# A change to a kernel

A Trainium2 kernel in raw Bass. Each change is traced through the code before it is run; then its result is given, and at the end why.

## The inputs

From the reference program:

~~~python
D_MODEL = 1024
BATCH = 1
SEQ = 1024
DEPTH = 1
GRID_W = 64
CTX_LEN = 256
HEAD_DIM = 64
DIFF_HEADS = 4
DIFF_V_DIM = 2 * HEAD_DIM
GQA_HEADS = 8
GQA_KV_HEADS = 2
MIX_WIDTH = DIFF_HEADS * DIFF_V_DIM + GQA_HEADS * HEAD_DIM
IN_SIZES = (DIFF_HEADS * 2 * HEAD_DIM, DIFF_HEADS * 2 * HEAD_DIM, DIFF_HEADS * DIFF_V_DIM,
            GQA_HEADS * HEAD_DIM, GQA_KV_HEADS * HEAD_DIM, GQA_KV_HEADS * HEAD_DIM)
IN_WIDTH = sum(IN_SIZES)
ROPE_THETA = 10000.0
Q_BLOCK = 128
N_EXPERTS = 64
N_GROUPS = 8
TOPK_GROUPS = 4
TOP_K = 8
EXPERT_DIM = 256
SHARED_DIM = 256
ROUTED_SCALE = 2.5
EXPERT_BLOCK = 256
N_MOD = 6
EPS = 1e-6
kernel_name = "hybrid_diffattn_gqa_moe_dit_block"
_drawn_inputs = setup_inputs
def setup_inputs(seed: int = 0) -> dict:
    key = jax.random.key(seed)
    ks = jax.random.split(key, 32)
    f32 = jnp.float32
    def nrm(k, shape, scale):
        return jax.random.normal(k, shape, f32) * scale
    def gain(k, shape):
        return 1.0 + 0.1 * jax.random.normal(k, shape, f32)
    L, D = DEPTH, D_MODEL
    return {
        "x": nrm(ks[0], (BATCH, SEQ, D), 1.0),
        "c": nrm(ks[1], (BATCH, D), 1.0),
        "ctx": nrm(ks[2], (BATCH, CTX_LEN, D), 1.0),
        "c_ctx": nrm(ks[3], (D,), 1.0),
        "w_mod": nrm(ks[4], (L, D, N_MOD * D), D ** -0.5),
        "b_mod": nrm(ks[5], (L, N_MOD * D), 0.02),
        "g_pre_mix": gain(ks[6], (L, D)),
        "g_post_mix": gain(ks[7], (L, D)),
        "w_in": nrm(ks[8], (L, D, IN_WIDTH), D ** -0.5),
        "q_norm_g": gain(ks[9], (L, HEAD_DIM)),
        "k_norm_g": gain(ks[10], (L, HEAD_DIM)),
        "lambda_q1": nrm(ks[11], (L, HEAD_DIM), 0.1),
        "lambda_k1": nrm(ks[12], (L, HEAD_DIM), 0.1),
        "lambda_q2": nrm(ks[13], (L, HEAD_DIM), 0.1),
        "lambda_k2": nrm(ks[14], (L, HEAD_DIM), 0.1),
        "subln_g": gain(ks[15], (L, DIFF_V_DIM)),
        "w_out": nrm(ks[16], (L, MIX_WIDTH, D), MIX_WIDTH ** -0.5),
        "g_pre_ffn": gain(ks[17], (L, D)),
        "g_post_ffn": gain(ks[18], (L, D)),
        "w_router": nrm(ks[19], (L, D, N_EXPERTS), D ** -0.5),
        "router_bias": nrm(ks[20], (L, N_EXPERTS), 0.01),
        "w_exp_gate": nrm(ks[21], (L, N_EXPERTS, D, EXPERT_DIM), D ** -0.5),
        "w_exp_up": nrm(ks[22], (L, N_EXPERTS, D, EXPERT_DIM), D ** -0.5),
        "w_exp_down": nrm(ks[23], (L, N_EXPERTS, EXPERT_DIM, D), EXPERT_DIM ** -0.5),
        "w_sh_gate": nrm(ks[24], (L, D, SHARED_DIM), D ** -0.5),
        "w_sh_up": nrm(ks[25], (L, D, SHARED_DIM), D ** -0.5),
        "w_sh_down": nrm(ks[26], (L, SHARED_DIM, D), SHARED_DIM ** -0.5),
    }
def setup_inputs(seed=0):
    import zlib
    import numpy as np
    out = dict(_drawn_inputs(seed))
    spreads = {}
    factors = {}
    for name, (base, spread) in spreads.items():
        noise = np.random.default_rng([zlib.crc32(name.encode()), seed]).standard_normal(out[name].shape)
        drawn = base * np.exp(spread * noise) if base else spread * noise
        out[name] = __import__('jax').numpy.asarray(drawn.astype(out[name].dtype))
    for name, factor in factors.items():
        out[name] = (out[name] * factor).astype(out[name].dtype)
    return out
~~~

## The kernel

This version passes the check below. Parts that the changes do not touch are left out, as marked.

~~~python
import math
from contextlib import ExitStack
import numpy as np
import concourse.bass as bass
from concourse import mybir
F32 = mybir.dt.float32
BF16 = mybir.dt.bfloat16
I32 = mybir.dt.int32
U32 = mybir.dt.uint32
ALU = mybir.AluOpType
ACT = mybir.ActivationFunctionType
AX = mybir.AxisListType
P = 128
D = 1024
KD = D // P
SEQ, CTX = 1024, 256
NT, NC = SEQ // P, CTX // P
KT_N = NT + NC
KEYS = SEQ + CTX
HD = 64
DH, GH, GKV = 4, 8, 2
NP = 8
NH = 2 * NP
QKW = 1664
NHEADS = QKW // HD
# ... lines 26 to 34 left out
DIFF_V = 2 * HD
# ... lines 36 to 38 left out
SCALE = HD ** -0.5
# ... lines 40 to 48 left out
def chain(eng, s, start=0):
    n = [0]
    def step(ins):
        n[0] += 1
        ins.then_inc(s, 1)
        eng.wait_ge(s, start + n[0])
    step.n = n
    return step
A1, B1, A1C, B1C, A2, B2, G1, G2 = range(8)
def modulation(b, a, ident, rows, nlam, mhalf, w_in, s_win):
    nc = b.nc
    SL, SW = 2, 512
    NS = 6 * D // SW
    with ExitStack() as ph:
# ... lines 63 to 70 left out
        lamv = b.sb(ph, "lambda_vecs", [P, 4, HD])
        lamj = b.sb(ph, "lambda_prod", [P, 2, HD])
# ... lines 73 to 93 left out
        def _(sp):
# ... lines 95 to 99 left out
            with sp.Fori(1, NS // SL) as i:
                for u in range(SL):
                    sp.wait_ge(s_prod, i * SL + (u - SL + 1))
                    sp.dma_start(ring[:, u], wm[:, :, ds(i * (SL * SW) + u * SW, SW)]).then_inc(s_slab[u], 16)
            sp.dma_start(w_in[:], a["w_in"][0].rearrange("(k p) n -> p k n", p=P)).then_inc(s_win, 16)
        @block.scalar
        def _(act):
            act.dma_start(ident[:], a["k_ident"]).then_inc(s_small, 16)
            act.dma_start(sel[:], a["k_select"]).then_inc(s_small, 16)
            act.dma_start(brow[:], a["b_mod"].broadcast_to([2, 6 * D])).then_inc(s_small, 16)
            for j, g in enumerate(("g_pre_mix", "g_post_mix", "g_pre_ffn", "g_post_ffn")):
                act.dma_start(grow[:, j], a[g].broadcast_to([2, D])).then_inc(s_small, 16)
            for j, v in enumerate(("lambda_q1", "lambda_k1", "lambda_q2", "lambda_k2")):
                act.dma_start(lamv[:, j], a[v].broadcast_to([P, HD])).then_inc(s_small, 16)
# ... lines 114 to 117 left out
            for n in range(1, 16, 2):
                act.wait_ge(s_bc, n + 1)
                r, h = divmod(n, 2)
                act.activation(rows[:, r, h * 512:(h + 1) * 512], ps[:, n % 8], ACT.Copy).then_inc(s_out, 1)
        @block.vector
        def _(dve):
# ... lines 124 to 128 left out
            nc.vector.tensor_tensor(silu[:].rearrange("p k c -> p c k"), sg[:], cs[:], ALU.mult).then_inc(s_silu, 1)
            dve.wait_ge(s_small, NSMALL * 16)
            step(nc.vector.tensor_tensor(lamj[:, 0], lamv[:, 0], lamv[:, 1], ALU.mult))
            step(nc.vector.tensor_tensor(lamj[:, 1], lamv[:, 2], lamv[:, 3], ALU.mult))
            nc.vector.tensor_reduce(lamt[:, 0:2], lamj[:], AX.X, ALU.add).then_inc(s_lam, 1)
# ... lines 134 to 137 left out
            with dve.Fori(0, NS // SL) as i:
                for u in range(SL):
                    dve.wait_ge(s_prod, i * SL + u + 1)
                    at = i * (SL * SW) + u * SW
                    nc.vector.tensor_tensor(mflat[:, ds(at, SW)], ps[0:2, u], brow[:, ds(at, SW)], ALU.add).then_inc(s_row, 1)
            dve.wait_ge(s_row, NS)
            nc.vector.scalar_tensor_tensor(mrow[:, 1], mrow[:, 1], 1.0, grow[:, 0], ALU.add, ALU.mult)
            nc.vector.scalar_tensor_tensor(mrow[:, 4], mrow[:, 4], 1.0, grow[:, 2], ALU.add, ALU.mult)
            nc.vector.tensor_tensor(mrow[:, 2], mrow[:, 2], grow[:, 1], ALU.mult)
            nc.vector.tensor_tensor(mrow[:, 5], mrow[:, 5], grow[:, 3], ALU.mult).then_inc(s_rows, 1)
# ... lines 148 to 152 left out
        def _(pe):
            pe.wait_ge(s_silu, 1)
            with pe.Fori(0, NS // SL) as i:
# ... lines 156 to 161 left out
                    for k in range(KD):
                        last = nc.tensor.matmul(ps[0:2, u], silu[:, k], ring[:, u, k], start=(k == 0), stop=(k == KD - 1))
                    last.then_inc(s_prod, 1)
            pe.wait_ge(s_rows, 1)
            srcs = [(1, 0), (0, 0), (1, 1), (0, 1), (4, 0), (3, 0), (2, 0), (5, 0)]
            for n in range(16):
                r, h = divmod(n, 2)
                src, who = srcs[r]
                if n >= 8:
                    pe.wait_ge(s_out, 8)
                nc.tensor.matmul(ps[:, n % 8], sel[:, who], mrow[:, src, h * 512:(h + 1) * 512],
                                 start=True, stop=True).then_inc(s_bc, 1)
def projections(b, a, ident, rows, mhalf, w_in, s_win, kT, vv, qT_d):
    nc = b.nc
    TURNS = KT_N // 2
    with ExitStack() as ph:
        xt = [b.sb(ph, f"x_tile{u}", [P, D]) for u in range(2)]
        hT = [b.sb(ph, f"hT{u}", [P, KD, P]) for u in range(2)]
        qk = b.sb(ph, "qk_rows", [P, QKW])
        t1 = b.sb(ph, "rope_a", [P, QKW])
        t2 = b.sb(ph, "rope_b", [P, QKW])
        rt = [b.sb(ph, f"rope_table{u}", [P, 2, HD]) for u in range(2)]
        junk = b.sb(ph, "square_out", [P, D], BF16)
        ssq = b.sb(ph, "sum_squares", [P, 2, 2])
        hss = b.sb(ph, "head_squares", [P, 32])
        gq = b.sb(ph, "q_gain", [P, HD])
        gk = b.sb(ph, "k_gain", [P, HD])
        qTs = b.sb(ph, "qT_stage", [P, NP, P])
        psT = b.pb(ph, "ps_transpose", [P, 3, 512])
        psC = b.pb(ph, "ps_chunk", [P, 5, 512])
        s_x = [b.sem(ph, f"x_loaded{u}") for u in range(2)]
        s_rt = [b.sem(ph, f"rope_loaded{u}") for u in range(2)]
        s_gain = b.sem(ph, "gain_loaded")
        s_sq = b.sem(ph, "sum_square")
        s_h = b.sem(ph, "h_ready")
        s_T = b.sem(ph, "group_transposed")
        s_Te = b.sem(ph, "group_out")
        s_ch = b.sem(ph, "chunk_done")
        s_che = b.sem(ph, "chunk_out")
        s_rh = b.sem(ph, "h_rstd")
        s_hv = b.sem(ph, "head_mean_square")
        s_rr = b.sem(ph, "head_rstd")
        s_pool = b.sem(ph, "p_pool")
        s_rope = b.sem(ph, "rope_done")
        s_qd = b.sem(ph, "qT_stored")
        s_dve = b.sem(ph, "p_dve")
        block = ph.enter_context(nc.Block())
# ... lines 209 to 216 stand in the diff
        @block.sync
        def _(sp):
            sp.dma_start(gq[:], a["q_norm_g"].broadcast_to([P, HD])).then_inc(s_gain, 16)
            sp.dma_start(gk[:], a["k_norm_g"].broadcast_to([P, HD])).then_inc(s_gain, 16)
# ... lines 221 to 241 stand in the diff
            def square(i, u):
                act.wait_ge(s_x[u], i * 16 + 16)
                if not (isinstance(i, int) and i + u == 0):
                    act.wait_ge(s_sq, i * 2 + u)
                act.activation(junk[:], xt[u][:], ACT.Square, scale=D ** -0.5, accum_out=ssq[:, u, 0:1]).then_inc(s_sq, 1)
            def out_h(i, u):
# ... lines 248 to 255 stand in the diff
                if c == 1 and u == 0 and not (isinstance(i, int) and i == 0):
                    act.wait_ge(s_rope, i * 2)
                for o, w, kind, at in CH[c][2]:
                    src = psC[:, c, o:o + w]
                    if kind == "gq":
                        src = src.rearrange("p (a j d) -> p a j d", a=2, d=HD)
                        dst = qk[:, at:at + w].rearrange("p (j a d) -> p a j d", a=2, d=HD)
                    elif kind == "qk":
                        dst = qk[:, at:at + w]
# ... lines 265 to 303 stand in the diff
                pool.wait_ge(s_sq, i * 2 + (u + 1))
                nc.gpsimd.tensor_tensor(ssq[:, u, 1:2], ssq[:, u, 0:1], mhalf[:, 16:17], ALU.add).then_inc(s_pool, 1)
                pool.wait_ge(s_pool, own)
                nc.gpsimd.tensor_tensor(ssq[:, u, 1:2], ssq[:, u, 1:2], mhalf[:, 0:1], ALU.pow).then_inc(s_rh, 1)
            def rstd_heads(i, u, own):
                pool.wait_ge(s_hv, i * 2 + (u + 1))
                nc.gpsimd.tensor_tensor(hss[:, 16:26], hss[:, 0:10], mhalf[:, 16:26], ALU.add).then_inc(s_pool, 1)
                pool.wait_ge(s_pool, own)
                nc.gpsimd.tensor_tensor(hss[:, 16:26], hss[:, 16:26], mhalf[:, 0:10], ALU.pow).then_inc(s_rr, 1)
            def turn(i, last):
                rstd_heads(i, 0, i * 4 + 3)
                if not last:
                    rstd_h(i + 1, 0, i * 4 + 4)
                    rstd_h(i + 1, 1, i * 4 + 5)
                rstd_heads(i, 1, i * 4 + (4 if last else 6))
            rstd_h(0, 0, 1)
            rstd_h(0, 1, 2)
            with pool.Fori(0, TURNS - 1) as i:
                turn(i, False)
# ... lines 323 to 329 stand in the diff
                ra, rb = (A1C, B1C) if isinstance(i, int) and i == 0 else (A1, B1)
                step(nc.vector.scalar_tensor_tensor(xt[u][:], xt[u][:], sc, rows[:, ra], ALU.mult, ALU.mult))
# ... lines 332 to 340 stand in the diff
                    step(nc.vector.scalar_tensor_tensor(J, X, 1.0 / HD, X, ALU.mult, ALU.mult))
                    ins = nc.vector.tensor_reduce(hss[:, hs:hs + nh], J, AX.X, ALU.add)
                ins.then_inc(s_hv, 1)
                dve.wait_ge(s_rr, i * 2 + (u + 1))
                for at, nh, gain, hs in normed:
                    X = qk[:, at:at + nh * HD].rearrange("p (h d) -> p h d", d=HD)
                    r = hss[:, 16 + hs:16 + hs + nh]
# ... lines 348 to 365 stand in the diff
                if not last:
# ... lines 367 to 381 stand in the diff
                if isinstance(i, int) and i * NGR + n < 3:
                    return
                pe.wait_ge(s_Te, i * NGR + (n - 2))
            def t_h(i, u):
                pe.wait_ge(s_h, i * 2 + (u + 1))
                for g in range(2):
                    bank_free(i, HG[u] + g)
# ... lines 389 to 397 stand in the diff
                        pe.wait_ge(s_che, i * 10 + (5 * (u - 1) + c + 1))
# ... lines 399 to 423 stand in the diff
    with ExitStack() as ph:
        qT = b.sb(ph, "qT", [P, NP, P])
        pr = b.sb(ph, "probs", [P, 2, KEYS])
        pT = b.sb(ph, "probsT", [P, 2, KT_N, P])
        mx = b.sb(ph, "chunk_max", [P, 4, 4])
        nb = b.sb(ph, "neg_max", [P, 4])
        sm = b.sb(ph, "chunk_sum", [P, 4, 4])
        rs = b.sb(ph, "row_scale", [P, 8])
        o1 = b.sb(ph, "o_first", [P, DIFF_V])
        o2 = b.sb(ph, "o_diff", [P, DIFF_V])
        oj = b.sb(ph, "o_square", [P, DIFF_V])
        ob = b.sb(ph, "o_tile", [P, D])
        sg = b.sb(ph, "sub_gain", [P, DIFF_V])
        psS = b.pb(ph, "ps_scores", [P, 3, 512])
        psP = b.pb(ph, "ps_probsT", [P, 3, 512])
        psO = b.pb(ph, "ps_out", [P, 2, 512])
        s_q = [b.sem(ph, f"qT_loaded{h}") for h in range(2)]
        s_g = b.sem(ph, "sub_gain_loaded")
        s_qk = b.sem(ph, "scores_chunk")
        s_nb = b.sem(ph, "neg_max_ready")
        s_exp = b.sem(ph, "probs_chunk")
        s_tp = b.sem(ph, "probsT_chunk")
        s_pta = b.sem(ph, "probsT_by_act")
        s_ptd = b.sem(ph, "probsT_by_dve")
        s_pv = b.sem(ph, "pv_done")
        s_of = b.sem(ph, "o_bank_read")
        s_ov = b.sem(ph, "o_mean_square")
        s_or = b.sem(ph, "o_rstd")
        s_ob = b.sem(ph, "o_part")
        s_od = b.sem(ph, "o_stored")
        s_obfree = b.sem(ph, "o_tile_free")
        s_carry = b.sem(ph, "a_carry")
        s_dve = b.sem(ph, "a_dve")
        block = ph.enter_context(nc.Block())
        C3 = 3 * NH
        def half(tile, h):
            return qT_d[ds(tile, 1)].rearrange("o p n -> (o p) n")[:, h * 512:(h + 1) * 512]
        @block.sync
        def _(sp):
            sp.dma_start(sg[:], a["subln_g"].broadcast_to([P, DIFF_V])).then_inc(s_g, 16)
            for h in range(2):
                sp.dma_start(qT[:, 4 * h:4 * h + 4].rearrange("p j n -> p (j n)"), half(NC, h)).then_inc(s_q[h], 16)
            with sp.Fori(0, NT - 1) as i:
                for h in range(2):
                    sp.wait_ge(s_qk, i * C3 + (h + 1) * (C3 // 2))
                    sp.dma_start(qT[:, 4 * h:4 * h + 4].rearrange("p j n -> p (j n)"), half(i + (NC + 1), h)).then_inc(s_q[h], 16)
        @block.gpsimd
        def _(pool):
            pool.sem_inc(s_obfree, 1)
            with pool.Fori(0, NT) as i:
# ... lines 474 to 478 left out
                pool.sem_inc(s_carry, 1)
                pool.dma_start(o_d[ds(i * P, P), :], ob[:]).then_inc(s_od, 16)
                pool.wait_ge(s_od, i * 16 + 16)
                pool.sem_inc(s_obfree, 1)
        @block.scalar
        def _(act):
            act.sem_inc(s_exp, 3)
            with act.Fori(0, NT) as i:
# ... lines 487 to 492 left out
                for k in range(NH):
                    for j in (0, 2):
                        o, w = CW[j]
                        act.wait_ge(s_tp, i * C3 + (3 * k + j + 1))
                        act.activation(pT[:, k % 2, o // P:(o + w) // P], psP[:, j, 0:w].rearrange("p (t n) -> p t n", n=P),
                                       ACT.Copy).then_inc(s_pta, 1)
# ... lines 499 to 501 left out
        def _(dve):
            dve.sem_inc(s_of, 2)
            dve.wait_ge(s_g, 16)
            first = chain(dve, s_dve)
            first(nc.vector.tensor_scalar_mul(sg[:], sg[:], 1.0 - LAM_INIT))
            STEPS = NH * 3 + DH * (2 + 3) + GH * 2
            with dve.Fori(0, NT) as i:
                step = chain(dve, s_dve, i * STEPS + 1)
                def maxes(k):
                    for j, (o, w) in enumerate(CW):
                        dve.wait_ge(s_qk, i * C3 + (3 * k + j + 1))
                        ins = nc.vector.reduce_max(mx[:, k % 4, j:j + 1], psS[:, j, 0:w], AX.X)
                        if j == 1:
                            step(ins)
                    step(ins)
                    step(nc.vector.reduce_max(mx[:, k % 4, 3:4], mx[:, k % 4, 0:3], AX.X))
                    nc.vector.tensor_scalar_mul(nb[:, k % 4:k % 4 + 1], mx[:, k % 4, 3:4], -SCALE).then_inc(s_nb, 1)
                def finish(k):
# ... lines 520 to 527 left out
                    elif p < DH:
                        step(nc.vector.tensor_tensor(rs[:, 2:3], r, nlam[:], ALU.mult))
                        dve.wait_ge(s_of, i * NH + (k + 2))
                        nc.vector.scalar_tensor_tensor(o2[:], psO[:, k % 2, 0:DIFF_V], rs[:, 2:3], o1[:], ALU.mult, ALU.add).then_inc(s_of, 1)
                        dve.wait_ge(s_of, i * NH + (k + 3))
                        nc.vector.tensor_tensor_reduce(out=oj[:], in0=o2[:], in1=o2[:], scale=1.0 / DIFF_V, scalar=EPS,
                                                       op0=ALU.mult, op1=ALU.add, accum_out=rs[:, 3:4]).then_inc(s_ov, 1)
                        dve.wait_ge(s_or, i * DH + (p + 1))
                        nc.vector.scalar_tensor_tensor(ob[:, p * DIFF_V:(p + 1) * DIFF_V], o2[:], rs[:, 5:6], sg[:],
                                                       ALU.mult, ALU.mult).then_inc(s_ob, 1)
                    else:
                        j = p - DH
                        at = 512 + (j + 4 * h) * HD
                        nc.vector.tensor_scalar_mul(ob[:, at:at + HD], psO[:, k % 2, 0:HD], r).then_inc(s_of, 1)
# ... lines 542 to 553 left out
                assert step.n[0] == STEPS, step.n[0]
        @block.tensor
        def _(pe):
            with pe.Fori(0, NT) as i:
                def qk_(k):
# ... lines 559 to 562 left out
                    for j, (o, w) in enumerate(CW):
                        pe.wait_ge(s_exp, i * C3 + (3 * k + j + 1))
                        nc.tensor.matmul(psS[:, j, 0:w], qT[h * HD:(h + 1) * HD, p], kT[h * HD:(h + 1) * HD, kp, o:o + w],
                                         start=True, stop=True).then_inc(s_qk, 1)
                qk_(0)
                for k in range(NH):
# ... lines 569 to 576 left out
                    c, w = (p * DIFF_V, DIFF_V) if p < DH else (512 + h * HD, HD)
# ... lines 578 to 588 left out
def output_and_router(b, a, ident, rows, mhalf, x1, entry, mask, o_d, h2_d, y_d):
    nc = b.nc
    TURNS = NT // 2
    with ExitStack() as ph:
# ... lines 593 to 628 left out
        def _(sp):
# ... lines 630 to 632 left out
            with sp.Fori(0, TURNS - 1) as i:
                for u in range(2):
                    sp.wait_ge(S["T"], i * GR + (GO[u] + 2))
                    sp.dma_start(ot[u][:], o_d[ds(i * (2 * P) + (2 + u) * P, P), :]).then_inc(s_o[u], 16)
                    sp.wait_ge(S["x1"], i * 2 + (u + 1))
                    sp.dma_start(xr[u][:], a["tokens"][ds(i * (2 * P) + (CTX + (2 + u) * P), P), :]).then_inc(s_xr[u], 16)
        @block.gpsimd
        def _(pool):
            with pool.Fori(0, TURNS) as i:
                for u in range(2):
                    m = ms[:, u]
                    pool.wait_ge(S["sqP"], i * 4 + (2 * u + 2))
                    nc.gpsimd.tensor_tensor(m[:, 2:3], m[:, 0:1], m[:, 1:2], ALU.add).then_inc(S["pool"], 1)
                    pool.wait_ge(S["pool"], i * 6 + (3 * u + 1))
                    nc.gpsimd.tensor_tensor(m[:, 3:4], m[:, 2:3], mhalf[:, 16:17], ALU.add).then_inc(S["pool"], 1)
# ... lines 648 to 650 left out
                    nc.gpsimd.tensor_tensor(m[:, 6:7], m[:, 5:6], mhalf[:, 16:17], ALU.add).then_inc(S["pool"], 1)
# ... lines 652 to 654 left out
                    pool.sem_inc(S["carry"], 1)
                    pool.dma_start(h2_d[ds(i * (2 * P) + u * P, P), :], h2[u][:]).then_inc(S["h2_stored"], 16)
                for u in range(2):
                    pool.wait_ge(S["yout"], i * 2 + (u + 3))
                    pool.sem_inc(S["carry"], 1)
                    pool.dma_start(y_d[ds(i * (2 * P) + u * P, P), :], yb[u][:]).then_inc(S["y_stored"], 16)
                pool.wait_ge(S["h2_stored"], i * 32 + 32)
                pool.wait_ge(S["y_stored"], i * 32 + 32)
                pool.sem_inc(S["hold"], 1)
        @block.scalar
        def _(act):
# ... lines 666 to 670 left out
            act.dma_start(bias[:], a["router_bias"].broadcast_to([P, E])).then_inc(S["weights"], 16)
            act.sem_inc(S["Te"], 2)
            act.sem_inc(S["yout"], 2)
            act.sem_inc(S["expR"], 1)
            with act.Fori(0, TURNS) as i:
                def out_T(dst, n, w=4):
                    act.wait_ge(S["T"], i * GR + (n + 1))
                    act.activation(dst, psT[:, n % 2, 0:w * P].rearrange("p (k n) -> p k n", n=P), ACT.Copy).then_inc(S["Te"], 1)
                def squares(u):
# ... lines 680 to 685 left out
                    act.activation(junk[:], x1[:, ds(i * 2 + u, 1)].rearrange("p o n -> p (o n)"), ACT.Square,
# ... lines 687 to 693 left out
                def y_out(u):
                    for h in range(2):
                        act.wait_ge(S["down"], i * 4 + (2 * u + h + 1))
                        ins = act.activation(yb[u][:, h * 512:(h + 1) * 512], psY[:, 2 * u + h], ACT.Copy)
                    ins.then_inc(S["yout"], 1)
# ... lines 699 to 715 left out
        def _(dve):
            STEPS = 2 * (2 + 3 + 23)
            dve.sem_inc(S["hold"], 1)
            dve.sem_inc(S["act"], 1)
            dve.wait_ge(S["weights"], NW * 16)
            with dve.Fori(0, TURNS) as i:
                step = chain(dve, S["dve"], i * STEPS)
                def residual(u):
                    X = x1[:, ds(i * 2 + u, 1)].rearrange("p o n -> p (o n)")
# ... lines 725 to 727 left out
                    step(nc.vector.scalar_tensor_tensor(tmp[:], Y, ms[:, u, 4:5], rows[:, G1], ALU.mult, ALU.mult))
                    nc.vector.tensor_tensor(X, tmp[:], xr[u][:], ALU.add).then_inc(S["x1"], 1)
                    dve.wait_ge(S["rs2"], i * 2 + (u + 1))
                    dve.wait_ge(S["x1"], i * 2 + (u + 1))
                    step(nc.vector.scalar_tensor_tensor(tmp[:], X, ms[:, u, 7:8], rows[:, A2], ALU.mult, ALU.mult))
                    if u == 0:
                        dve.wait_ge(S["hold"], i + 1)
                    nc.vector.tensor_tensor(h2[u][:].rearrange("p (k q) -> p q k", k=KD), tmp[:].rearrange("p (q k) -> p q k", k=KD),
                                            rows[:, B2].rearrange("p (q k) -> p q k", k=KD), ALU.add).then_inc(S["h2"], 1)
                def shared_act(u):
# ... lines 738 to 740 left out
                    step(nc.vector.tensor_tensor(gb[:], gb[:], psG[:, 0:FE], ALU.mult))
                    nc.vector.tensor_tensor(ga[u][:], gb[:], psG[:, FE:2 * FE], ALU.mult).then_inc(S["act"], 1)
                def route(u):
                    def steph(ins):
                        step(ins)
                        dve.sem_inc(S["carry"], 1)
# ... lines 747 to 750 left out
                    steph(nc.vector.tensor_tensor(sel, s, bias[:], ALU.add))
                    for g in range(NG):
                        ins = nc.vector.max(g8[:, g], sel[:, g * 8:(g + 1) * 8])
                    step(ins)
                    steph(nc.vector.tensor_tensor(r8[:, 0], g8[:, :, 0], g8[:, :, 1], ALU.add))
# ... lines 756 to 759 left out
                    step(nc.vector.tensor_scalar(r8[:, 4], r8[:, 3], -1.0, BIG, ALU.add, ALU.mult))
                    v3 = lambda t: t.rearrange("p (g e) -> p g e", g=NG)
                    gm = r8[:, 3].unsqueeze(2).broadcast_to([P, NG, 8])
                    pen = r8[:, 4].unsqueeze(2).broadcast_to([P, NG, 8])
                    step(nc.vector.tensor_tensor(v3(m), v3(sel), gm, ALU.mult))
                    steph(nc.vector.tensor_tensor(v3(m), v3(m), pen, ALU.add))
# ... lines 766 to 768 left out
                    M = mask[:, ds(i * 2 + u, 1)].rearrange("p o e -> p (o e)")
                    nc.vector.tensor_copy(M, rw[:, 3])
                    step(nc.vector.tensor_tensor_reduce(out=W, in0=s, in1=rw[:, 3], scale=1.0, scalar=0.0, op0=ALU.mult,
                                                        op1=ALU.add, accum_out=r8[:, 1, 0:1]))
                    step(nc.vector.reciprocal(r8[:, 1, 1:2], r8[:, 1, 0:1]))
                    step(nc.vector.tensor_scalar(W, W, r8[:, 1, 1:2], ROUTED_SCALE, ALU.mult, ALU.mult))
                    EN = entry[:, ds(i * 2 + u, 1)].rearrange("p o e c -> p (o e) c")
                    for c in range(3):
                        step(nc.vector.tensor_copy(rwb[:, c], W))
                        ins = nc.vector.tensor_copy(EN[:, :, 2 + c], rwb[:, c])
                        if c < 2:
                            step(nc.vector.tensor_tensor(W, W, rwb[:, c], ALU.subtract))
                    ins.then_inc(S["routed"], 1)
# ... lines 782 to 787 left out
                assert step.n[0] == STEPS, step.n[0]
        @block.tensor
        def _(pe):
            pe.wait_ge(S["weights"], NW * 16)
            with pe.Fori(0, TURNS) as i:
# ... lines 793 to 835 left out
def routing_tables(b, a, ident, entry, mask, rank, tab):
    nc = b.nc
    with ExitStack() as ph:
        before = b.sb(ph, "before", [P, P])
# ... lines 840 to 862 left out
        def _(pool):
# ... lines 864 to 867 left out
            nc.gpsimd.tensor_copy(entry[:, :, :, 1].rearrange("p t e -> p (t e)"), part[:].broadcast_to([P, NT * E]))
        @block.vector
        def _(dve):
# ... lines 871 to 878 left out
            step(nc.vector.scalar_tensor_tensor(rk, ps[:], 1.0, mf, ALU.add, ALU.mult))
            step(nc.vector.tensor_scalar_add(rk, rk, -1.0))
            cf, nbk, cum, ne, od, cmp, t0, t1, t2, t3 = (w[:, j] for j in range(10))
# ... lines 882 to 885 left out
            step(nc.vector.tensor_tensor_scan(cum, one[:], nbk, 0.0, ALU.mult, ALU.add))
            step(nc.vector.tensor_scalar_min(ne, nbk, 1.0))
            step(nc.vector.tensor_tensor_scan(od, one[:], ne, 0.0, ALU.mult, ALU.add))
# ... lines 889 to 892 left out
            step(nc.vector.tensor_tensor(t0, cmp, nbk, ALU.mult))
            step(nc.vector.tensor_tensor(t1, cmp, ne, ALU.mult))
            step(nc.vector.reduce_sum(cl[:, 0:1], cmp, AX.X))
            step(nc.vector.reduce_sum(st, t0, AX.X))
            step(nc.vector.reduce_sum(cl[:, 2:3], t1, AX.X))
            step(nc.vector.tensor_tensor(cl[:, 1:2], part[:], st, ALU.subtract))
            step(nc.vector.tensor_scalar_min(cl[:, 1:2], cl[:, 1:2], 8.0))
            step(nc.vector.tensor_scalar(t2, od, part[:], None, ALU.is_le))
            step(nc.vector.reduce_sum(cl[:, 3:4], t2, AX.X))
            step(nc.vector.tensor_scalar_add(p3, part[:], -(WS - 1.0)))
            step(nc.vector.tensor_scalar(t3, od, p3, None, ALU.is_le))
            step(nc.vector.tensor_tensor(t3, t3, nbk, ALU.mult))
# ... lines 905 to 908 left out
            for c in range(6):
                nc.vector.tensor_copy(tab[0:1, c, 0:P], pt[0:1, c // 3, (c % 3) * P:(c % 3 + 1) * P])
                step(nc.vector.tensor_copy(tab[0:1, c, P:P + 8],
                                           pt[0:1, c // 3, (c % 3 + 1) * P - 1:(c % 3 + 1) * P].broadcast_to([1, 8])))
# ... lines 913 to 932 left out
def experts(b, a, ident, entry, rank, tab, h2_d, y_d):
    nc = b.nc
    RING = 8
    with ExitStack() as ph:
# ... lines 937 to 966 left out
        def read(eng, c, at, hi):
            return eng.value_load(tab[0:1, c, ds(at, 1)], min_val=0, max_val=hi)
        def blocks(eng, body):
            turns = eng.value_load(tab[0:1, 5, 2:3], min_val=1, max_val=NBLK // 2)
            with eng.Fori(0, turns) as i:
# ... lines 972 to 975 left out
        def _(sp):
# ... lines 977 to 979 left out
            def load(n, u):
                e = read(sp, 3, n, E - 1)
                sp.dma_start(wgu[:, u, :, 0:FE], a["w_exp_gate"][0, ds(e, 1)].rearrange("o (p k) n -> (o p) k n", k=KD)).then_inc(s_w[u], 16)
                sp.dma_start(wgu[:, u, :, FE:], a["w_exp_up"][0, ds(e, 1)].rearrange("o (p k) n -> (o p) k n", k=KD)).then_inc(s_w[u], 16)
                sp.dma_start(wdn[:, u], a["w_exp_down"][0, ds(e, 1)].rearrange("o (k p) n -> p (o k) n", p=P)).then_inc(s_w[u], 16)
            load(0, 0)
            with sp.Fori(0, E // WS) as i:
                for u in range(WS):
                    n = i * WS + (u + 1)
                    with sp.If(n < loaded):
# ... lines 990 to 993 left out
                        sp.sem_inc(S["landed"], 1)
            for u in range(WS):
                with sp.If(((loaded + (WS - 1)) & (WS - 1)) == u):
                    sp.wait_ge(s_w[u], ((loaded + (WS - 1)) // WS) * 48)
                    sp.sem_inc(S["landed"], 1)
        @block.gpsimd
        def _(pool):
            def gather(n, u, first=False):
                pool.wait_ge(S["tok"], n + 1)
                if not first:
                    pool.wait_ge(S["xT"], n * 2 - 2)
                pool.sem_inc(S["carry"], 1)
                pool.indirect_dma_start(xg[u][:], None, h2_d, bass.IndirectOffsetOnAxis(ap=ti[u][:, 0:1], axis=0),
                                        bounds_check=SEQ - 1).then_inc(s_gather[u], 16)
            def body(i, n, u):
                gather(n + 3, 1 - u)
                pool.wait_ge(S["scat"], n * 16 + 16)
                pool.sem_inc(S["scatok"], 1)
                pool.wait_ge(S["y0"], n + 2)
                pool.wait_ge(S["y1"], n + 2)
                pool.sem_inc(S["carry"], 1)
                pool.indirect_dma_start(y_d, bass.IndirectOffsetOnAxis(ap=si[u][:, 0:1], axis=0), yb[u][:], None,
                                        bounds_check=SEQ + P - 1, compute_op=ALU.add).then_inc(S["scat"], 16)
# ... lines 1017 to 1019 left out
            pool.sem_inc(S["scatok"], 1)
# ... lines 1021 to 1028 left out
        def _(act):
            def out_x(n):
                for g in range(2):
                    act.wait_ge(S["xT"], n * 2 + (g + 1))
                    act.activation(hT[:, 4 * g:4 * g + 4], psX[:, g].rearrange("p (k n) -> p k n", n=P), ACT.Copy).then_inc(S["hT"], 1)
# ... lines 1034 to 1036 left out
            def out_a(n):
                act.wait_ge(S["aTp"], n + 1)
                act.activation(aT[:], psA[:, 0:2 * P].rearrange("p (k n) -> p k n", n=P), ACT.Copy).then_inc(S["aT"], 1)
            def body(i, n, u):
# ... lines 1041 to 1044 left out
                act.activation(yb[u][:, 0:512], psY[:, 0], ACT.Copy, scale=wn[:, u:u + 1]).then_inc(S["y0"], 1)
                out_a(n + 1)
            act.sem_inc(S["y0"], 1)
# ... lines 1048 to 1053 left out
        def _(dve):
            HEAD, STEPS = 1 + 4 * 6 + 3, 3 + 6 + 1
            dve.wait_ge(S["const"], 32)
            dve.sem_inc(S["y1"], 1)
            first = chain(dve, S["dve"])
            first(nc.vector.tensor_scalar_add(part[:, 1:2], part[:, 0:1], float(SEQ)))
            def one_hot(n, head=False):
# ... lines 1061 to 1064 left out
                nc.vector.tensor_tensor(oh[:], count[:, ds(j * P, P)].unsqueeze(1).broadcast_to([P, NT, P]),
                                        rank[:, :, ds(e, 1)].broadcast_to([P, NT, P]), ALU.is_equal).then_inc(S["oh"], 1)
            def indices(n, turn, u, step, head=False):
# ... lines 1068 to 1070 left out
                at = n & (RING - 1)
                W, T = wr[:, ds(at, 1)], sr[:, ds(at, 1)]
                step(nc.vector.scalar_tensor_tensor(tk[:, 0:1], pc[:, 0:1], float(P), pc[:, 1:2], ALU.mult, ALU.add))
                step(nc.vector.tensor_scalar(tk[:, 1:2], pc[:, NPC - 1:NPC], -1.0, 1.0, ALU.mult, ALU.add))
                step(nc.vector.tensor_tensor(tk[:, 1:2], tk[:, 1:2], part[:, 1:2], ALU.mult))
                step(nc.vector.tensor_tensor(T, tk[:, 0:1], tk[:, 1:2], ALU.add))
                step(nc.vector.tensor_tensor(tk[:, 2:3], pc[:, 2:3], pc[:, 3:4], ALU.add))
                step(nc.vector.tensor_tensor(W, tk[:, 2:3], pc[:, 4:5], ALU.add))
                if not head:
                    dve.wait_ge(s_gather[u], turn * 16)
                nc.vector.tensor_copy(ti[u][:], tk[:, 0:1]).then_inc(S["tok"], 1)
            def gate(n, step):
# ... lines 1083 to 1085 left out
                step(nc.vector.tensor_tensor(gb[:], gb[:], psG[:, 0:FE], ALU.mult))
                nc.vector.tensor_tensor(ga[:], gb[:], psG[:, FE:2 * FE], ALU.mult).then_inc(S["act"], 1)
            def body(i, n, u):
                step = chain(dve, S["dve"], n * STEPS + HEAD)
                dve.wait_ge(S["scatok"], n + 1)
                step(nc.vector.tensor_copy(wn[:, u:u + 1], wr[:, ds(n & (RING - 1), 1)]))
                nc.vector.tensor_copy(si[u][:], sr[:, ds(n & (RING - 1), 1)]).then_inc(S["target"], 1)
# ... lines 1093 to 1097 left out
                assert step.n[0] == STEPS
            one_hot(0, True)
            indices(0, 0, 0, first, True)
            one_hot(1)
            indices(1, 0, 1, first, True)
            one_hot(2)
            indices(2, 1, 0, first)
            one_hot(3)
            gate(0, first)
            indices(3, 1, 1, first)
            one_hot(4)
            assert first.n[0] == HEAD
            blocks(dve, body)
        @block.tensor
        def _(pe):
            def pieces(n, head=False):
# ... lines 1114 to 1117 left out
                for t in range(NT):
                    last = nc.tensor.matmul(psI[:, 0:NPC], oh[:, t], entry[:, t, ds(e, 1)].rearrange("p o c -> p (o c)"),
                                            start=(t == 0), stop=(t == NT - 1))
                last.then_inc(S["pieces"], 1)
            def t_x(turn, u):
                pe.wait_ge(s_gather[u], turn * 16 + 16)
# ... lines 1124 to 1128 left out
            def gate_up(n):
# ... lines 1130 to 1132 left out
                for k in range(KD):
                    last = nc.tensor.matmul(psG[:], hT[:, k], wgu[:, ds(q & (WS - 1), 1), k].rearrange("p o n -> p (o n)"),
                                            start=(k == 0), stop=(k == KD - 1))
                last.then_inc(S["gu"], 1)
            def down(n):
# ... lines 1138 to 1141 left out
                for h in range(2):
                    for k in range(2):
                        last = nc.tensor.matmul(psY[:, h], aT[:, k], wdn[:, ds(q & (WS - 1), 1), k, h * 512:(h + 1) * 512].rearrange("p o n -> p (o n)"),
# ... lines 1145 to 1157 left out
            pe.sem_inc(S["dn"], 1)
# ... lines 1159 to 1167 left out
def final(b, a, rows, mhalf, x1, y_d, out):
    nc = b.nc
    with ExitStack() as ph:
# ... lines 1171 to 1197 left out
        def _(pool):
            for t in range(NT):
                pool.wait_ge(s_sq, t + 1)
                nc.gpsimd.tensor_tensor(ms[:, 1, t:t + 1], ms[:, 0, t:t + 1], mhalf[:, 16:17], ALU.add).then_inc(s_pool, 1)
# ... lines 1202 to 1204 left out
        def _(dve):
            step = chain(dve, s_dve)
            for t in range(NT):
                dve.wait_ge(s_rs, t + 1)
                step(nc.vector.scalar_tensor_tensor(yt[:, t], yt[:, t], ms[:, 2, t:t + 1], rows[:, G2], ALU.mult, ALU.mult))
                nc.vector.tensor_tensor(yt[:, t], yt[:, t], x1[:, t], ALU.add).then_inc(s_o, 1)
def ds(start, size):
    return bass.ds(start, size)
def program(nc, a, out):
    b = Build(nc)
    qT_d = nc.dram_tensor("qT_scratch", [KT_N, P, NP * P], F32).ap()
# ... lines 1216 to 1218 left out
    with ExitStack() as top:
# ... lines 1220 to 1224 left out
        with ExitStack() as kv:
            with ExitStack() as ph:
# ... lines 1227 to 1230 left out
                projections(b, a, ident, rows, mhalf, w_in, s_win, kT, vv, qT_d)
            attention(b, a, ident, nlam, mhalf, kT, vv, qT_d, o_d)
# ... lines 1233 to 1241 left out
def rope_table():
    n = HD // 4
# ... lines 1244 to 1246 left out
    t = np.zeros((KEYS, 2, HD), np.float32)
# ... lines 1248 to 1251 left out
def kernel(**inputs):
# ... lines 1253 to 1255 left out
    host = {k: np.ascontiguousarray(v) for k, v in inputs.items() if k not in ("x", "ctx")}
    host["tokens"] = np.concatenate([np.asarray(inputs["ctx"])[0], np.asarray(inputs["x"])[0]], axis=0)
# ... lines 1258 to 1264 left out
    host["k_count"] = np.ascontiguousarray(np.broadcast_to(np.arange(9 * P, dtype=np.float32), (P, 9 * P)))
# ... lines 1266 to 1275 left out
~~~

## The check

Each version is built for the chip and then run in the instruction-level simulator with its race detector on. The run must end, and the outputs must be finite and agree with the reference within bounds. A version can fail by a data race, a semaphore race, a deadlock, NaN or inf, wrong values, a read of memory that it has not written, or a refusal by the build. The simulator fills memory that was never written with NaN and refuses most reads of bytes that still belong to an earlier tile. The race detector takes semaphore waits and drains, with what follows from them, as order. Queue order serves between TensorE's matmuls and transposes, except in the row-tile case below; on another engine it does not order a compute instruction's write after an earlier compute instruction's read, whatever the distance. It also counts as data races, when nothing orders them, two engines on one PSUM bank and 32-partition quadrant, reads included; two matmuls from different row tiles of one tiling mode into one bank and quadrant; and two Pool instructions in which different Q7 cores both read or both write the same 16 partitions, the cores being counted from each operand's start partition. A wait on an engine's compute instruction covers its earlier compute instructions. Most reads of SBUF or PSUM bytes last written under another tensor's name are refused, padding included.

## Change 1, to the kernel above

~~~diff
--- before.py
+++ after.py
@@ -209,8 +209,12 @@
         CH = [(1024, 512, [(0, 512, "v", 0)]), (512, 512, [(0, 512, "qk", 1024)]),
               (2048, 256, [(0, 128, "qk", 1536), (128, 128, "v", 512)]),
               (0, 512, [(0, 512, "qk", 0)]), (1536, 512, [(0, 512, "gq", 512)])]
-        HG, QG = (0, 2), (4, 8)
+        HG, QG = (0, 6), (2, 8)
         NGR = 12
+        def skipped(i, c):
+            return isinstance(i, int) and i == 0 and c >= 3
+        def first_qk(i, u):
+            return TURNS * NGR + 4 * u if isinstance(i, int) and i == TURNS - 1 else (i + 1) * NGR + QG[u]
         QKG = [([1024 + j * P for j in range(4)], "k", 0), ([1536], "k", 4),
                ([j * P for j in range(4)], "q", 0), ([512 + j * P for j in range(4)], "q", 4)]
         xa, rope = a["tokens"], a["k_rope"]
@@ -221,21 +225,25 @@
             for u in range(2):
                 sp.dma_start(xt[u][:], xa[u * P:(u + 1) * P, :]).then_inc(s_x[u], 16)
                 sp.dma_start(rt[u][:], rope[u * P:(u + 1) * P]).then_inc(s_rt[u], 16)
-            def turn(i, last):
-                if not last:
-                    for u in range(2):
-                        sp.wait_ge(s_T, i * NGR + (HG[u] + 2))
-                        sp.dma_start(xt[u][:], xa[ds(i * (2 * P) + (2 + u) * P, P), :]).then_inc(s_x[u], 16)
-                for u in range(2):
-                    if not last:
-                        sp.wait_ge(s_rope, i * 2 + (u + 1))
-                        sp.dma_start(rt[u][:], rope[ds(i * (2 * P) + (2 + u) * P, P)]).then_inc(s_rt[u], 16)
-                    sp.wait_ge(s_Te, i * NGR + (QG[u] + 4))
-                    sp.dma_start(qT_d[ds(i * 2 + u, 1)].rearrange("o p n -> (o p) n"),
-                                 qTs[:].rearrange("p j n -> p (j n)")).then_inc(s_qd, 16)
-            with sp.Fori(0, TURNS - 1) as i:
-                turn(i, False)
-            turn(TURNS - 1, True)
+            def store(i, u):
+                sp.wait_ge(s_Te, first_qk(i, u) + 4)
+                sp.dma_start(qT_d[ds(i * 2 + u, 1)].rearrange("o p n -> (o p) n"),
+                             qTs[:].rearrange("p j n -> p (j n)")).then_inc(s_qd, 16)
+            def turn(i, first=False):
+                for u in range(2):
+                    sp.wait_ge(s_T, i * NGR + (HG[u] + 2))
+                    sp.dma_start(xt[u][:], xa[ds(i * (2 * P) + (2 + u) * P, P), :]).then_inc(s_x[u], 16)
+                    if not first:
+                        store(i - 1, u)
+                for u in range(2):
+                    sp.wait_ge(s_rope, i * 2 + (u + 1))
+                    sp.dma_start(rt[u][:], rope[ds(i * (2 * P) + (2 + u) * P, P)]).then_inc(s_rt[u], 16)
+            turn(0, True)
+            with sp.Fori(1, TURNS - 1) as i:
+                turn(i)
+            for t in (TURNS - 2, TURNS - 1):
+                for u in range(2):
+                    store(t, u)
             sp.wait_ge(s_qd, KT_N * 16)
         @block.scalar
         def _(act):
@@ -248,8 +256,10 @@
                 for g in range(2):
                     act.wait_ge(s_T, i * NGR + (HG[u] + g + 1))
                     act.activation(hT[u][:, 4 * g:4 * g + 4], psT[:, (HG[u] + g) % 3].rearrange("p (k n) -> p k n", k=4),
-                                   ACT.Copy).then_inc(s_Te, 1)
+                                   ACT.Copy).then_inc(s_Te, 5 if isinstance(i, int) and i == 0 and g == 1 else 1)
             def out_chunk(i, u, c):
+                if skipped(i, c):
+                    return
                 act.wait_ge(s_ch, i * 10 + (5 * u + c + 1))
                 if c == 1 and u == 1:
                     act.wait_ge(s_rope, i * 2 + 1)
@@ -265,39 +275,40 @@
                     else:
                         dst = vv[:, ds(i * 2 + u, 1), at:at + w].rearrange("p o n -> p (o n)")
                     ins = act.activation(dst, src, ACT.Copy)
-                ins.then_inc(s_che, 1)
-            def out_qk(i, u):
+                ins.then_inc(s_che, 3 if skipped(i, 3) and c == 2 else 1)
+            def out_qk(i, u, first=False):
                 for g, (cols, kind, at) in enumerate(QKG):
-                    n = QG[u] + g
-                    act.wait_ge(s_T, i * NGR + (n + 1))
+                    n = g + (4 * u if isinstance(i, int) and i == TURNS - 1 else QG[u])
+                    act.wait_ge(s_T, first_qk(i, u) + (g + 1))
                     w = len(cols) * P
                     src = psT[:, n % 3, 0:w].rearrange("p (k n) -> p k n", n=P)
                     if kind == "k":
                         dst = kT[:, at:at + len(cols), ds(i * (2 * P) + u * P, P)]
                     else:
                         dst = qTs[:, at:at + 4]
-                        if at == 0 and not (isinstance(i, int) and i == 0 and u == 0):
+                        if at == 0 and (u == 1 or not first):
                             act.wait_ge(s_qd, i * 32 + 16 * u)
                     act.activation(dst, src, ACT.Copy).then_inc(s_Te, 1)
-            def turn(i, last):
-                out_h(i, 0)
-                for c in range(5):
-                    out_chunk(i, 0, c)
-                out_h(i, 1)
-                if not last:
-                    square(i + 1, 0)
-                for c in range(5):
-                    out_chunk(i, 1, c)
-                    if c == 2 and not last:
-                        square(i + 1, 1)
-                out_qk(i, 0)
-                out_qk(i, 1)
+            def turn(i, first=False, second=False, last=False):
+                for u in range(2):
+                    out_h(i, u)
+                    if u == 1 and not last:
+                        square(i + 1, 0)
+                    if not first:
+                        out_qk(i - 1, u, second)
+                    for c in range(5):
+                        out_chunk(i, u, c)
+                        if c == 2 and u == 1 and not last:
+                            square(i + 1, 1)
             square(0, 0)
             square(0, 1)
-            turn(0, False)
-            with act.Fori(1, TURNS - 1) as i:
-                turn(i, False)
-            turn(TURNS - 1, True)
+            turn(0, first=True)
+            turn(1, second=True)
+            with act.Fori(2, TURNS - 1) as i:
+                turn(i)
+            turn(TURNS - 1, last=True)
+            out_qk(TURNS - 1, 0)
+            out_qk(TURNS - 1, 1)
         @block.gpsimd
         def _(pool):
             def rstd_h(i, u, own):
@@ -323,7 +334,7 @@
             turn(TURNS - 1, True)
         @block.vector
         def _(dve):
-            STEPS = 2 * (1 + 6 + 1)
+            HEAD, STEPS = 3, 2 * (1 + 6 + 1)
             def make_h(step, u, i):
                 dve.wait_ge(s_rh, i * 2 + (u + 1))
                 sc = ssq[:, u, 1:2]
@@ -332,9 +343,14 @@
                 nc.vector.tensor_tensor(xt[u][:], xt[u][:], rows[:, rb], ALU.add).then_inc(s_h, 1)
             def rotary(step, u, i):
                 dve.wait_ge(s_che, i * 10 + (5 * u + 5))
-                if not (isinstance(i, int) and i == 0 and u == 0):
-                    dve.wait_ge(s_T, i * NGR + (QG[0] + 4 if u else 0))
-                normed = [(1536, 2, gk, 8), (512, 8, gq, 0)]
+                ctx = isinstance(i, int) and i == 0
+                if u == 1:
+                    dve.wait_ge(s_T, first_qk(i, 0) + 4)
+                elif not ctx:
+                    dve.wait_ge(s_T, i * NGR + (QG[1] + 4))
+                normed = [(1536, 2, gk, 8), (512, 8, gq, 0)][:1 if ctx else 2]
+                at0 = 1024 if ctx else 0
+                nh0 = (QKW - at0) // HD
                 for at, nh, gain, hs in normed:
                     X = qk[:, at:at + nh * HD].rearrange("p (h d) -> p h d", d=HD)
                     J = t2[:, at:at + nh * HD].rearrange("p (h d) -> p h d", d=HD)
@@ -348,18 +364,18 @@
                     step(nc.vector.tensor_tensor(X, X, r.unsqueeze(2).broadcast_to([P, nh, HD]), ALU.mult))
                     step(nc.vector.tensor_tensor(X, X, gain[:].unsqueeze(1).broadcast_to([P, nh, HD]), ALU.mult))
                 dve.wait_ge(s_rt[u], i * 16 + 16)
-                cosb = rt[u][:, 0:1, :].broadcast_to([P, NHEADS, HD])
-                nc.vector.tensor_tensor(t1[:].rearrange("p (h d) -> p h d", d=HD),
-                                        qk[:].rearrange("p (h d) -> p h d", d=HD), cosb, ALU.mult)
+                cosb = rt[u][:, 0:1, :].broadcast_to([P, nh0, HD])
+                nc.vector.tensor_tensor(t1[:, at0:].rearrange("p (h d) -> p h d", d=HD),
+                                        qk[:, at0:].rearrange("p (h d) -> p h d", d=HD), cosb, ALU.mult)
                 for f in range(2):
-                    X5 = qk[:].rearrange("p (h f s d) -> p f h s d", f=2, s=2, d=16)[:, f]
-                    T5 = t2[:].rearrange("p (h f s d) -> p f h s d", f=2, s=2, d=16)[:, f]
+                    X5 = qk[:, at0:].rearrange("p (h f s d) -> p f h s d", f=2, s=2, d=16)[:, f]
+                    T5 = t2[:, at0:].rearrange("p (h f s d) -> p f h s d", f=2, s=2, d=16)[:, f]
                     S5 = rt[u][:, 1, :].rearrange("p (f s d) -> p f s d", f=2, s=2)[:, f]
                     for s_ in range(2):
                         ins = nc.vector.tensor_tensor(T5[:, :, s_], X5[:, :, 1 - s_],
-                                                      S5[:, s_:s_ + 1].broadcast_to([P, NHEADS, 16]), ALU.mult)
+                                                      S5[:, s_:s_ + 1].broadcast_to([P, nh0, 16]), ALU.mult)
                 step(ins)
-                nc.vector.tensor_tensor(t1[:], t1[:], t2[:], ALU.add).then_inc(s_rope, 1)
+                nc.vector.tensor_tensor(t1[:, at0:], t1[:, at0:], t2[:, at0:], ALU.add).then_inc(s_rope, 1)
             def turn(i, last, base):
                 step = chain(dve, s_dve, base)
                 rotary(step, 0, i)
@@ -367,15 +383,17 @@
                     make_h(step, 0, i + 1)
                     make_h(step, 1, i + 1)
                 rotary(step, 1, i)
-                assert step.n[0] == (14 if last else STEPS), step.n[0]
+                assert step.n[0] == (10 if isinstance(i, int) and i == 0 else 14 if last else STEPS), step.n[0]
             dve.wait_ge(s_gain, 32)
             step = chain(dve, s_dve)
+            nc.vector.memset(t1[:, 0:1024], 0.0)
+            step(nc.vector.memset(hss[:], 1.0))
             make_h(step, 0, 0)
             make_h(step, 1, 0)
-            turn(0, False, 2)
+            turn(0, False, HEAD)
             with dve.Fori(1, TURNS - 1) as i:
-                turn(i, False, i * STEPS + 2)
-            turn(TURNS - 1, True, (TURNS - 1) * STEPS + 2)
+                turn(i, False, i * STEPS + (HEAD - 6))
+            turn(TURNS - 1, True, (TURNS - 1) * STEPS + (HEAD - 6))
         @block.tensor
         def _(pe):
             def bank_free(i, n):
@@ -389,9 +407,11 @@
                     for k in range(4):
                         c = (4 * g + k) * P
                         last = nc.tensor.transpose(psT[:, (HG[u] + g) % 3, k * P:(k + 1) * P], xt[u][:, c:c + P], ident[:])
-                    last.then_inc(s_T, 1)
+                    last.then_inc(s_T, 5 if isinstance(i, int) and i == 0 and g == 1 else 1)
             def chunks(i, u):
                 for c, (src, w, _) in enumerate(CH):
+                    if skipped(i, c):
+                        continue
                     if c == 0:
                         pe.wait_ge(s_Te, i * NGR + (HG[u] + 2))
                     if not (isinstance(i, int) and i == 0 and u == 0):
@@ -399,25 +419,27 @@
                     for k in range(KD):
                         last = nc.tensor.matmul(psC[:, c, 0:w], hT[u][:, k], w_in[:, k, src:src + w],
                                                 start=(k == 0), stop=(k == KD - 1))
-                    last.then_inc(s_ch, 1)
+                    last.then_inc(s_ch, 3 if skipped(i, 3) and c == 2 else 1)
             def t_qk(i, u):
                 pe.wait_ge(s_rope, i * 2 + (u + 1))
                 for g, (cols, _, _) in enumerate(QKG):
-                    n = QG[u] + g
-                    bank_free(i, n)
+                    n = g + (4 * u if isinstance(i, int) and i == TURNS - 1 else QG[u])
+                    pe.wait_ge(s_Te, first_qk(i, u) + (g - 2))
                     for k, c in enumerate(cols):
                         last = nc.tensor.transpose(psT[:, n % 3, k * P:(k + 1) * P], t1[:, c:c + P], ident[:])
                     last.then_inc(s_T, 1)
-            def turn(i):
+            def turn(i, first=False):
                 for u in range(2):
                     t_h(i, u)
+                    if not first:
+                        t_qk(i - 1, u)
                     chunks(i, u)
-                t_qk(i, 0)
-                t_qk(i, 1)
             pe.wait_ge(s_win, 16)
-            turn(0)
+            turn(0, True)
             with pe.Fori(1, TURNS) as i:
                 turn(i)
+            t_qk(TURNS - 1, 0)
+            t_qk(TURNS - 1, 1)
 def attention(b, a, ident, nlam, mhalf, kT, vv, qT_d, o_d):
     nc = b.nc
     CW = [(0, 512), (512, 512), (1024, 256)]
~~~

### Trace

1. The diff by hunk.
- Tables: `HG` becomes (0, 6), `QG` becomes (2, 8). New `skipped` covers turn 0 with c ≥ 3. New `first_qk` gives a group index.
- Sync: stores of `qTs` move one turn later; the x and rope loads are reordered.
- Scalar: `out_h` and `out_chunk` get increments of 5 and 3 in turn 0. `out_qk(i - 1, u)` moves into turn i.
- Vector: the context rotary covers columns 1024 up. `t1[:, 0:1024]` and `hss` get memsets, and step bases shift.
- Tensor: `t_qk(i - 1, u)` sits between `t_h` and `chunks`. The last turn's two come after the loop.

2. Group numbers and PSUM banks. With `NGR = 12`, turn i on TensorE issues 12i+0,1 (h, u=0), 12i+2..5 (qk of i−1, u=0), 12i+6,7 (h, u=1), 12i+8..11 (qk of i−1, u=1). Modulo 3 the banks go 0,1,2,0,1,2 without a break. The tail has `first_qk(4, u)` = 60+4u and n = 4u+g, and 60 is divisible by 3, so the rotation holds. ScalarE uses the same n.

3. Turn 0 issues only groups 0, 1, 6, 7. Does `s_T` stay aligned? It takes 1, then 6 (+5), 7, then 12. `s_Te` goes the same way. `out_h(0, 0)` waits 1 and 2, `out_h(0, 1)` waits 7 and 8: each is met only by its own transpose. `bank_free(0, 6)` waits `s_Te` ≥ 4, met at 6, after group 0 was read; group 7 waits 5. In turn 1, group 12 waits 10 and 13 waits 11, both met at 12, when bank 0's and bank 1's turn-0 groups are out. Group 14 waits 12.

4. For `s_ch` and `s_che`, turn 0 gives 1, 2, 5, 6, 7, 10. Rotary waits 5 and 10. `chunks(0, 1)` waits 1, 2, 3, and `chunks(1, 0)` waits 6 to 10. The jump from 2 to 5 lands on chunk 2, the last one issued, so no wait passes early.

5. Is an increment of 5 or 3 on an engine instruction legal? The Trainium skill's main page lists compute semaphores as incrementing by 1 and DMA semaphores by 16. No printed engine instruction uses another number, though `act.sem_inc(s_exp, 3)` uses 3 on the sequencer. Nothing printed shows a refusal; this stays a residual risk.

6. Skipped columns. Context K lies at 1024..1663, filled by chunks 1 and 2; V comes from chunks 0 and 2. Chunks 3 and 4 are query columns. `t_qk(0, u)` still transposes `t1` columns 0..1023. Who writes them? `nc.vector.memset(t1[:, 0:1024], 0.0)`, ahead of `step(nc.vector.memset(hss[:], 1.0))`, whose wait covers it; `s_rope` carries the order to TensorE. `qT_d` tiles 0 and 1 get zeros, and attention starts at `half(NC, h)`, tile 2. Pool reads `hss[:, 0:10]` while only columns 8 and 9 are reduced; the memset makes the rest 1.0, so `pow` stays finite. `nh0` is 10, and 10·64 = 640 = 1664−1024, so the views fit. `qk[:, 0:1024]` is unread in turn 0.

7. Step counts. A full rotary takes 2+4+1 = 7, a context rotary 1+2+1 = 4. Turn 0 is 4+1+1+4 = 10, as asserted. The head is 1 memset step plus 2 `make_h` = 3. Turn 0 ends at 13; turn 1's base is 16+3−6 = 13. The last base is 61, following the same line.

8. `t1` has one copy. Rotary(i, 1) waits `first_qk(i, 0) + 4`: 18 for turn 0, when `t_qk(0, 0)` (14..17) is done, and 64 for turn 4. Rotary(i, 0) waits 12i+12: 24 for turn 1, after `t_qk(0, 1)` (20..23), and 60 for turn 4. Both overwrites follow the reads. `qk` rewrites keep the c == 1 waits: `s_rope` ≥ 2i for u=0 and 2i+1 for u=1.

9. `qTs` and the stores. `store(i, u)` waits `first_qk + 4`, all four groups out. The next writer waits `s_qd` ≥ 32i+16u; only the first tile omits it, under `u == 1 or not first`. For `out_qk(4, 0)` that is 128, eight stores, issued by turns 1 to 3 (six) and by `store(3, 0)` and `store(3, 1)`. Each store waits for groups written after the previous store landed, so partial increments of two stores cannot mix.

10. Can the new order close a cycle? Turn 1: TensorE runs `t_h(1, 0)`, which needs `make_h(1, 0)`, done by VectorE before rotary(0, 1). Its squares sit in ScalarE's turn 0, and the loads for them follow `s_T` ≥ 2 and 8. `t_qk(0, 0)` needs rotary(0, 0), then rotary(0, 1) needs 18. Sync's turn 0 waits `s_rope` 2 before turn 1's x load; ScalarE meets that load only at `square(2, 0)`, after `out_qk(0, 0)`. TensorE's chunk 1 of (1, 0) needs `s_che` ≥ 7, already given.
A middle trip, i = 2: rotary(2, 0) waits 36, from `t_qk(1, 1)`, which needs rotary(1, 1) and ScalarE's `out_qk(1, 1)`. That one waits `s_qd` 48, from `store(1, 0)` in sync turn 2, waiting `s_Te` 30, already reached. `square(3, 1)` needs x from sync turn 2 after that store and `s_T` 32; both lie behind it.
The end: `out_qk(3, 1)` waits 112, met by `store(3, 0)` after the loop. Sync leaves its loop at `s_rope` 8, rotary(3, 1), which waits 54 from `t_qk(3, 0)` in turn 4. `t_qk(4, 0)` waits `s_rope` 9 and `s_Te` 58 upward; `t_qk(4, 1)` waits rotary(4, 1), which waits 64. No cycle appears.

11. Other reuse. `hT[u]` is rewritten after a wait on `t_h(i+1, u)`, which follows `chunks(i, u)` on TensorE's queue. `xt[u]` is reloaded after `s_T` 12i+HG+2, its own transposes. `rt[u]` is reloaded after its rotary. `ssq` is overwritten by a square whose load followed `t_h`, hence after `make_h` and Pool's read.

12. Weighing. Every changed count matches its event, and each shared buffer's reuse has a wait. The riskiest new access is the read of `t1[:, 0:1024]` for the context tiles, closed by the memset. What remains is the larger engine increments. The forecast is a pass.

Verdict before the run: it passes the check (chance of passing: 85 in 100).

### Result

The version passed the check.

## Why change 1 passed

A near version read memory that it had not written, or went out of bounds:

~~~text
RuntimeError: Attempt to read data for psum tensor ps_transpose (id: 2) accessed memory that's potentially conflicting with
  - ps_mod (line 46, 
~~~

From that version to this one (the hunks that bear on the fault; 5 others are left out):

~~~diff
--- before.py
+++ after.py
@@ -409,9 +408,8 @@
                         c = (4 * g + k) * P
                         last = nc.tensor.transpose(psT[:, (HG[u] + g) % 3, k * P:(k + 1) * P], xt[u][:, c:c + P], ident[:])
-                    last.then_inc(s_T, 1)
+                    last.then_inc(s_T, 5 if isinstance(i, int) and i == 0 and g == 1 else 1)
             def chunks(i, u):
                 for c, (src, w, _) in enumerate(CH):
-                    if isinstance(i, int) and i == 0 and c >= 3:
-                        pe.sem_inc(s_ch, 1)
+                    if skipped(i, c):
                         continue
                     if c == 0:
@@ -434,7 +432,5 @@
                 for u in range(2):
                     t_h(i, u)
-                    if first:
-                        pe.sem_inc(s_T, 4)
-                    else:
+                    if not first:
                         t_qk(i - 1, u)
                     chunks(i, u)
~~~

Turn 0 issues only groups 0, 1, 6 and 7, yet `s_T` must still reach 6 and 12 to keep the numbering. The fragile place is what carries the four missing counts of each tile.

The rule comes from the Trainium skill's PSUM page: an increment attached to an engine instruction fires on its completion, while a sequencer instruction waits only for dispatch of what precedes it.

Here `last.then_inc(s_T, 5 if isinstance(i, int) and i == 0 and g == 1 else 1)` puts the counts on group 1's and group 7's last transpose. `s_T` therefore goes 1, 6, 7, 12, and `out_h(0, 0)`, waiting for 1 and 2, reads finished banks.

The near version ran `pe.sem_inc(s_T, 4)` after `t_h`. That can lift `s_T` to 4 with no transpose complete, so ScalarE's waits for 1 and 2 pass and it reads a `ps_transpose` bank still holding `ps_mod` bytes. The message names both tensors; the reader is likely group 0 or 1, since groups 6 and 7 reuse banks 0 and 1.

`pe.sem_inc(s_ch, 1)` has the same form; its separate effect was not run.

The trace in hindsight. The forecast was right. Step 3 decided it: its sequence 1, 6, 7, 12 recounts, and "each is met only by its own transpose" holds because the counts ride on transposes. It did not state why that differs from a separate `sem_inc`, namely completion against dispatch. Step 4 does the same for `s_ch` and `s_che`: 1, 2, 5, 6, 7, 10. Step 7's step counts recount from the printed lines and the diff, and agree with `STEPS` and the asserts. The result settles step 5's doubt for build and simulator: increments of 5 and 3 on engine instructions are accepted; a chip run was not made. The zero fill in step 6 also held.

To carry over. When a change skips work but keeps semaphore numbering, check that the make-up counts sit on the last completing engine instruction, or behind a wait or an explicit drain that covers it. A separate sequencer increment after it, with neither between, can meet a wait while the transposes are still in flight.
